# A change to a kernel

A Trainium2 kernel in Tile. Each change is traced through the code before it is run; then its result is given, and at the end why.

## The reference

~~~python
import jax, jax.numpy as jnp
from jax import lax
import numpy as np
D_MODEL = 1024
BATCH = 1
SEQ = 1024
DEPTH = 1
CHUNK = 64
MIX_WIDTH = D_MODEL
CONV_WIDTH = MIX_WIDTH // 2
RET_WIDTH = MIX_WIDTH - CONV_WIDTH
RET_HEADS = 4
RET_HEAD_DIM = RET_WIDTH // RET_HEADS
CONV_KERNEL = 31
D_FF = 4 * D_MODEL
ROPE_BASE = 10000.0
EPS = 1e-6
IN_WIDTH = 2 * CONV_WIDTH + 4 * RET_WIDTH
kernel_name = "hybrid_conv_retention_encoder"
def rms_norm(x, g):
    xf = x.astype(jnp.float32)
    y = xf * lax.rsqrt(jnp.mean(xf * xf, axis=-1, keepdims=True) + EPS)
    return (y * g.astype(jnp.float32)).astype(x.dtype)
def layer_norm(x, g, b):
    xf = x.astype(jnp.float32)
    mu = jnp.mean(xf, axis=-1, keepdims=True)
    var = jnp.mean(jnp.square(xf - mu), axis=-1, keepdims=True)
    y = (xf - mu) * lax.rsqrt(var + EPS)
    return (y * g.astype(jnp.float32) + b.astype(jnp.float32)).astype(x.dtype)
def conv_group(u, w_dw, b_dw, ln_g, ln_b):
    a, gate = jnp.split(u, 2, axis=-1)
    h = a * jax.nn.sigmoid(gate)
    h = lax.conv_general_dilated(
        h, w_dw[:, None, :], window_strides=(1,),
        padding=[(CONV_KERNEL - 1, 0)],
        dimension_numbers=("NWC", "WIO", "NWC"),
        feature_group_count=CONV_WIDTH) + b_dw
    h = layer_norm(h, ln_g, ln_b)
    return jax.nn.silu(h)
def rotary(x, cos, sin):
    x1, x2 = jnp.split(x, 2, axis=-1)
    c = cos[None, :, None, :]
    s = sin[None, :, None, :]
    return jnp.concatenate([x1 * c - x2 * s, x1 * s + x2 * c], axis=-1)
def chunk_retention(q, k, v):
    b, s, h, d = q.shape
    n = s // CHUNK
    dt = q.dtype
    q = q.reshape(b, n, CHUNK, h, d)
    k = k.reshape(b, n, CHUNK, h, d)
    v = v.reshape(b, n, CHUNK, h, d)
    log_gamma = jnp.log(1.0 - jnp.exp2(-5.0 - jnp.arange(h, dtype=jnp.float32)))
    idx = jnp.arange(CHUNK, dtype=jnp.float32)
    dist = jnp.abs(idx[:, None] - idx[None, :])
    d_intra = jnp.exp(log_gamma[:, None, None] * dist[None]).astype(dt)
    w_key = jnp.exp(log_gamma[:, None] * (CHUNK - 1 - idx)[None]).astype(dt)
    w_qry = jnp.exp(log_gamma[:, None] * (idx + 1.0)[None]).astype(dt)
    g_chunk = jnp.exp(log_gamma * CHUNK).astype(dt)[None, :, None, None]
    scores = jnp.einsum("bnihd,bnjhd->bnhij", q, k) * d_intra
    o_intra = jnp.einsum("bnhij,bnjhe->bnihe", scores, v)
    kv = jnp.einsum("bnjhd,hj,bnjhe->nbhde", k, w_key, v)
    def step(state, kv_c):
        return state * g_chunk + kv_c, state
    _, s_prev = lax.scan(step, jnp.zeros((b, h, d, d), dt), kv)
    o_inter = jnp.einsum("bnihd,hi,nbhde->bnihe", q, w_qry, s_prev)
    return (o_intra + o_inter).reshape(b, s, h, d)
def retention_group(q, k, v, g, norm_g, cos, sin):
    b, s, _ = q.shape
    q = rotary(q.reshape(b, s, RET_HEADS, RET_HEAD_DIM), cos, sin)
    k = rotary(k.reshape(b, s, RET_HEADS, RET_HEAD_DIM), cos, sin) * (RET_HEAD_DIM ** -0.5)
    v = v.reshape(b, s, RET_HEADS, RET_HEAD_DIM)
    o = chunk_retention(q, k, v)
    o = rms_norm(o, norm_g.reshape(RET_HEADS, RET_HEAD_DIM))
    return o.reshape(b, s, RET_WIDTH) * jax.nn.silu(g)
def setup_inputs(seed: int = 0) -> dict:
    key = jax.random.key(seed)
    ks = jax.random.split(key, 16)
    f32 = jnp.float32
    nrm = lambda k, shape, scale: jax.random.normal(k, shape, f32) * scale
    return {
        "x": nrm(ks[0], (BATCH, SEQ, D_MODEL), 1.0),
        "norm1_g": 1.0 + nrm(ks[1], (DEPTH, D_MODEL), 0.02),
        "w_in": nrm(ks[2], (DEPTH, D_MODEL, IN_WIDTH), D_MODEL ** -0.5),
        "conv_w": nrm(ks[3], (DEPTH, CONV_KERNEL, CONV_WIDTH), CONV_KERNEL ** -0.5),
        "conv_b": nrm(ks[4], (DEPTH, CONV_WIDTH), 0.02),
        "conv_ln_g": 1.0 + nrm(ks[5], (DEPTH, CONV_WIDTH), 0.02),
        "conv_ln_b": nrm(ks[6], (DEPTH, CONV_WIDTH), 0.02),
        "ret_norm_g": 1.0 + nrm(ks[7], (DEPTH, RET_WIDTH), 0.02),
        "w_out": nrm(ks[8], (DEPTH, MIX_WIDTH, D_MODEL), MIX_WIDTH ** -0.5),
        "norm2_g": 1.0 + nrm(ks[9], (DEPTH, D_MODEL), 0.02),
        "w_ff1": nrm(ks[10], (DEPTH, D_MODEL, D_FF), D_MODEL ** -0.5),
        "w_ff2": nrm(ks[11], (DEPTH, D_FF, D_MODEL), D_FF ** -0.5),
        "final_g": 1.0 + nrm(ks[12], (D_MODEL,), 0.02),
    }
def reference(x, norm1_g, w_in, conv_w, conv_b, conv_ln_g, conv_ln_b, ret_norm_g,
              w_out, norm2_g, w_ff1, w_ff2, final_g):
    s = x.shape[1]
    pos = jnp.arange(s, dtype=jnp.float32)
    inv_freq = ROPE_BASE ** (-jnp.arange(0, RET_HEAD_DIM, 2, dtype=jnp.float32) / RET_HEAD_DIM)
    ang = pos[:, None] * inv_freq[None, :]
    cos = jnp.cos(ang).astype(x.dtype)
    sin = jnp.sin(ang).astype(x.dtype)
    split_at = [2 * CONV_WIDTH + i * RET_WIDTH for i in range(4)]
    for l in range(DEPTH):
        h = rms_norm(x, norm1_g[l])
        u = h @ w_in[l]
        u_conv, q, k, v, g = jnp.split(u, split_at, axis=-1)
        a_out = conv_group(u_conv, conv_w[l], conv_b[l], conv_ln_g[l], conv_ln_b[l])
        b_out = retention_group(q, k, v, g, ret_norm_g[l], cos, sin)
        x = x + jnp.concatenate([a_out, b_out], axis=-1) @ w_out[l]
        h = rms_norm(x, norm2_g[l])
        x = x + jnp.square(jax.nn.relu(h @ w_ff1[l])) @ w_ff2[l]
    return rms_norm(x, final_g)
_first_inputs = setup_inputs
def setup_inputs(seed=0):
    import zlib
    import numpy as np
    out = dict(_first_inputs(seed))
    spreads = {}
    factors = {'norm1_g': 2.859,
     'conv_b': 15.958,
     'conv_ln_g': 46.488,
     'conv_ln_b': 52.475,
     'ret_norm_g': 20.415,
     'norm2_g': 10.484,
     'final_g': 8.263}
    for name, (base, spread) in spreads.items():
        noise = np.random.default_rng([zlib.crc32(name.encode()), seed]).standard_normal(out[name].shape)
        drawn = base * np.exp(spread * noise) if base else spread * noise
        out[name] = __import__('jax').numpy.asarray(drawn.astype(out[name].dtype))
    for name, factor in factors.items():
        out[name] = (out[name] * factor).astype(out[name].dtype)
    return out
_narrow_inputs = setup_inputs
def setup_inputs(seed=0):
    out = dict(_narrow_inputs(seed))
    wider = {'conv_ln_g': 4.18, 'conv_ln_b': 3.82, 'ret_norm_g': 3.73, 'final_g': 3.23}
    for name, times in wider.items():
        mean = out[name].mean()
        out[name] = (mean + times * (out[name] - mean)).astype(out[name].dtype)
    return out
_drawn_inputs = setup_inputs
def setup_inputs(seed=0):
    import zlib
    import numpy as np
    out = dict(_drawn_inputs(seed))
    spreads = {}
    factors = {}
    for name, (base, spread) in spreads.items():
        noise = np.random.default_rng([zlib.crc32(name.encode()), seed]).standard_normal(out[name].shape)
        drawn = base * np.exp(spread * noise) if base else spread * noise
        out[name] = __import__('jax').numpy.asarray(drawn.astype(out[name].dtype))
    for name, factor in factors.items():
        out[name] = (out[name] * factor).astype(out[name].dtype)
    return out
~~~

## The kernel

This version passes the check below.

~~~python
from contextlib import ExitStack, contextmanager
import concourse.bass as bass
import concourse.tile as tile
from concourse import mybir
from concourse.masks import make_identity
from concourse._compat import with_exitstack
F32 = mybir.dt.float32
F32R = mybir.dt.float32r
BF16 = mybir.dt.bfloat16
AF = mybir.ActivationFunctionType
ALU = mybir.AluOpType
PSUM = bass.MemoryType.PSUM
P = 128
D = 1024
S = 1024
CW = 512
H = 4
KT = 31
PAD = KT - 1
CHUNK = 64
FF = 4096
EPS = 1e-6
ND = D // P
NB = S // P
NC = CW // P
NF = FF // P
HALF = 512
GB = 2
NG = NB // GB
@with_exitstack
def hybrid_layer_kernel(
    ctx: ExitStack,
    tc: tile.TileContext,
    x: bass.AP,
    x_cols: bass.AP,
    w_in: bass.AP,
    w_out: bass.AP,
    w1: bass.AP,
    w2: bass.AP,
    vecs: bass.AP,
    final_g: bass.AP,
    trig: bass.AP,
    decay: bass.AP,
    out: bass.AP,
):
    nc = tc.nc
    pool = lambda name, bufs, **kw: ctx.enter_context(tc.tile_pool(name=name, bufs=bufs, **kw))
    const = pool("const", 1)
    blkp = pool("blkp", NB)
    wp = pool("wp", 13)
    rawp = pool("rawp", 2)
    cp = pool("cp", 7)
    sp = pool("sp", 11)
    tiny = pool("tiny", 8)
    ps = pool("ps", 4, space=PSUM)
    pr = pool("pr", 4, space=PSUM)
    @contextmanager
    def background():
        kept = tc.cur_priority
        tc.cur_priority = kept + 1_000_000
        yield
        tc.cur_priority = kept
    ident = const.tile([P, P], F32, name="ident")
    make_identity(nc, ident)
    mhalf = const.tile([P, H], F32, name="mhalf")
    nc.gpsimd.memset(mhalf, -0.5)
    eps1 = const.tile([P, 1], F32, name="eps1")
    nc.gpsimd.memset(eps1, EPS)
    minus1 = const.tile([P, 1], F32, name="minus1")
    nc.gpsimd.memset(minus1, -1.0)
    NV = vecs.shape[1]
    vec = const.tile([P, NV], F32, name="vec")
    o = 0
    cols = {}
    for nm, n in (("n1", ND), ("n2", ND), ("lg", NC), ("lb", NC), ("rg", NC), ("cb", NC), ("cw", NC * KT)):
        cols[nm] = o
        o += n
    col = lambda nm, i: vec[:, cols[nm] + i : cols[nm] + i + 1]
    trg = const.tile([P, 2, NB, 64], F32, name="trg")
    dec = const.tile([P, H * P + 2 * H], F32, name="dec")
    mask = dec[:, 0 : H * P].rearrange("p (h t) -> p h t", h=H)
    vdec = dec[:, H * P : H * P + H]
    oeps = dec[:, H * P + H : H * P + 2 * H]
    gblk = [(1.0 - 2.0 ** (-5 - h)) ** P for h in range(H)]
    ordered = {mybir.EngineType.PE, mybir.EngineType.Activation, mybir.EngineType.DVE}
    def load_raw(src, spare=False):
        if spare:
            raw = cp.tile(list(src.shape), F32, tag="c", name="raw")
        else:
            raw = rawp.tile(list(src.shape), F32, tag="raw", name="raw")
        nc.sync.dma_start(raw, src)
        return raw
    def split(raw, scales, on_dve=False):
        w = wp.tile([P, 2] + list(raw.shape[1:]), F32R, tag="w", name="w")
        if scales is None:
            nc.scalar.activation(w[:, 0], raw, AF.Copy)
            nc.vector.tensor_tensor(w[:, 1], raw, w[:, 0].bitcast(F32), ALU.subtract)
        else:
            for i, s in enumerate(scales):
                if on_dve:
                    nc.vector.tensor_scalar(w[:, 0, i], raw[:, i], s, None, ALU.mult)
                else:
                    nc.scalar.activation(w[:, 0, i], raw[:, i], AF.Copy, scale=s)
                nc.vector.scalar_tensor_tensor(
                    w[:, 1, i], raw[:, i], s, w[:, 0, i].bitcast(F32), ALU.mult, ALU.subtract
                )
        return w
    def load_split(src, scales):
        return split(load_raw(src), scales)
    def mm3(acc, lh, ll, rh, rl, first, last):
        nc.tensor.matmul(acc, lhsT=lh, rhs=rh, start=first, stop=False)
        nc.tensor.matmul(acc, lhsT=lh, rhs=rl, start=False, stop=False)
        nc.tensor.matmul(acc, lhsT=ll, rhs=rh, start=False, stop=last)
    def rstd_of(var, scale, n=1):
        m = tiny.tile([P, H], F32, tag="m", name="m")
        nc.gpsimd.tensor_scalar(m[:, :n], var, scale, EPS, ALU.mult, ALU.add)
        r = tiny.tile([P, H], F32, tag="r", name="r")
        nc.gpsimd.tensor_tensor(r[:, :n], m[:, :n], mhalf[:, :n], ALU.pow)
        return r
    def mean_sq(src):
        tr = sp.tile([P, D], BF16, tag="s", name="trash")
        ss = tiny.tile([P, 1], F32, tag="ss1", name="ss")
        nc.scalar.activation(tr, src, AF.Square, scale=D**-0.5, accum_out=ss)
        return ss
    class Columns:
        def __init__(self):
            self.tiles = {}
        def new(self, h):
            for g in range(2):
                for k in range(2):
                    self.tiles[h, g, k] = wp.tile([P, 4, HALF], F32R, tag="w", name="cols")
        def quad(self, g, k, t):
            return self.tiles[t // 4, g, k][:, :, (t % 4) * P : (t % 4 + 1) * P]
        def block(self, d, k, t):
            return self.quad(d // 4, k, t)[:, d % 4]
        def half(self, d, k, h):
            return self.tiles[h, d // 4, k][:, d % 4]
    def columns_of(src, dst, t):
        if t % 4 == 0:
            dst.new(t // 4)
        for g in range(2):
            pt = pr.tile([P, 4, P], F32, tag="r", name="pt")
            for i in range(4):
                d = 4 * g + i
                nc.tensor.transpose(out=pt[:, i], in_=src[:, d * P : (d + 1) * P], identity=ident)
            split_evac(pt, dst.quad(g, 0, t), dst.quad(g, 1, t))
    def split_evac(src, hi, lo):
        nc.scalar.activation(hi, src, AF.Copy)
        nc.vector.tensor_tensor(lo, src, hi.bitcast(F32), ALU.subtract)
    blk = [blkp.tile([P, 2, CW], F32, tag="blk", name=f"blk{b}") for b in range(NB)]
    flat = lambda b: blk[b].rearrange("p n e -> p (n e)")
    hT = Columns()
    n1_of = lambda i: [col("n1", 2 * i), col("n1", 2 * i + 1)]
    def chunk_w(c):
        return [load_split(w_in[c, i], n1_of(i)) for i in range(ND // 2)]
    def proj_tokens(w, b, acc, d, first, last):
        lh = hT.block(d, 0, b)
        ll = hT.block(d, 1, b)
        mm3(acc, lh, ll, w[d // 2][:, 0, d % 2], w[d // 2][:, 1, d % 2], first, last)
    def bank(i):
        if i % 2:
            return pr.tile([P, HALF], F32, tag="r", name="acc")
        return ps.tile([P, HALF], F32, tag="mm", name="acc")
    def proj_group(w, blocks, i=0):
        accs = [bank(i) for _ in blocks]
        for d in range(ND):
            for a, b in zip(accs, blocks):
                proj_tokens(w, b, a, d, d == 0, d == ND - 1)
        return accs
    r1 = {}
    def evac_v(b, acc):
        nc.vector.scalar_tensor_tensor(
            blk[b][:, 0].rearrange("p (h e) -> p h e", h=H),
            acc.rearrange("p (h e) -> p h e", h=H),
            r1[b],
            vdec.unsqueeze(2).broadcast_to([P, H, P]),
            ALU.mult,
            ALU.mult,
        )
    def load_cols(t, parts=1):
        raw = cp.tile([P, ND, P], F32, tag="c", name="xcol")
        n = ND // parts
        for i in range(parts):
            nc.sync.dma_start(raw[:, i * n : (i + 1) * n], x_cols[t, :, i * n : (i + 1) * n])
        return raw
    def split_cols(raw, t):
        if t % 4 == 0:
            hT.new(t // 4)
        for g in range(2):
            split_evac(raw[:, 4 * g : 4 * g + 4], hT.quad(g, 0, t), hT.quad(g, 1, t))
    def stats(t):
        xt = cp.tile([P, D], F32, tag="c", name="xt")
        nc.sync.dma_start(xt, x[t * P : (t + 1) * P, :])
        r1[t] = const.tile([P, 1], F32, name=f"r1_{t}")
        m = tiny.tile([P, 1], F32, tag="nmr", name="m1")
        nc.gpsimd.tensor_tensor(m, mean_sq(xt), eps1, ALU.add)
        nc.gpsimd.tensor_tensor(r1[t], m, mhalf[:, 0:1], ALU.pow)
    raws = [rawp.tile([P, 2, CW], F32, tag="raw", name="raw")]
    xc = [cp.tile([P, ND, P], F32, tag="c", name="xcol")]
    nc.sync.dma_start(xc[0][:, 0:4], x_cols[0, :, 0:4])
    nc.sync.dma_start(vec, vecs)
    nc.sync.dma_start(raws[0][:, 0], w_in[0, 0][:, 0])
    nc.sync.dma_start(raws[0][:, 1], w_in[0, 0][:, 1])
    nc.sync.dma_start(xc[0][:, 4:8], x_cols[0, :, 4:8])
    raws.append(load_raw(w_in[0, 1]))
    raws += [load_raw(w_in[0, i], spare=True) for i in range(2, 4)]
    xc.append(load_cols(1))
    nc.sync.dma_start(dec, decay)
    with tc.manual_schedule(engines=ordered):
        split_cols(xc[0], 0)
        wv = [split(raws[i], n1_of(i)) for i in range(ND // 2)]
        acc0 = bank(0)
        for d in range(ND):
            proj_tokens(wv, 0, acc0, d, d == 0, d == ND - 1)
        split_cols(xc[1], 1)
    stats(0)
    for t in range(1, 4):
        if t > 1:
            split_cols(xc[t], t)
        xc.append(load_cols(t + 1))
        stats(t)
        acc = bank(0)
        for d in range(ND):
            proj_tokens(wv, t, acc, d, d == 0, d == ND - 1)
        evac_v(t - 1, acc0)
        acc0 = acc
    evac_v(3, acc0)
    for t in range(4, NB):
        if t > 4:
            xc.append(load_cols(t))
        split_cols(xc[t], t)
        stats(t)
    for b, acc in zip(range(4, 8), proj_group(wv, range(4, 8))):
        evac_v(b, acc)
    nc.sync.dma_start(trg, trig)
    ones = const.tile([P, P], F32, name="ones")
    nc.gpsimd.memset(ones, 1.0)
    r1_row = []
    for h in range(2):
        pb = pr.tile([P, 4, P], F32, tag="r", name="pb")
        for i in range(4):
            diag = sp.tile([P, P], F32, tag="s", name="diag")
            nc.gpsimd.tensor_scalar(diag, ident, r1[4 * h + i], None, ALU.mult)
            nc.tensor.matmul(pb[:, i], lhsT=ones, rhs=diag, start=True, stop=True)
        row = sp.tile([P, HALF], F32, tag="s", name="row")
        nc.scalar.activation(row, pb.rearrange("p i t -> p (i t)"), AF.Copy)
        r1_row.append(row)
    glu = []
    wc = [chunk_w(1)]
    for c in range(2):
        w = wc[c]
        for j in range(2):
            if j == 1:
                if c == 0:
                    wc.append(chunk_w(2))
                else:
                    wk = chunk_w(3)
            accs = [bank(j) for _ in range(4)]
            for d in range(ND):
                for q in range(2):
                    lo = (2 * j + q) * P
                    for h in range(2):
                        mm3(
                            accs[2 * q + h],
                            w[d // 2][:, 0, d % 2, lo : lo + P],
                            w[d // 2][:, 1, d % 2, lo : lo + P],
                            hT.half(d, 0, h),
                            hT.half(d, 1, h),
                            d == 0,
                            d == ND - 1,
                        )
            g = cp.tile([P, PAD + S], F32, tag="c", name="glu")
            nc.gpsimd.memset(g[:, 0:PAD], 0.0)
            for h in range(2):
                zg = sp.tile([P, HALF], F32, tag="s", name="zg")
                nc.vector.tensor_tensor(zg, accs[2 + h], r1_row[h], ALU.mult)
                sg = sp.tile([P, HALF], F32, tag="s", name="sg")
                nc.scalar.activation(sg, zg, AF.Sigmoid)
                sr = sp.tile([P, HALF], F32, tag="s", name="sr")
                nc.gpsimd.tensor_tensor(sr, sg, r1_row[h], ALU.mult)
                nc.vector.tensor_tensor(
                    g[:, PAD + h * HALF : PAD + (h + 1) * HALF], accs[h], sr, ALU.mult
                )
            glu.append(g)
    ys = []
    with background():
        for c in range(NC):
            y = cp.tile([P, S], F32, tag="c", name="y")
            tap = lambda k: col("cw", c * KT + k)
            nc.vector.tensor_scalar(y, glu[c][:, 0:S], tap(0), col("cb", c), ALU.mult, ALU.add)
            for k in range(1, KT):
                nc.vector.scalar_tensor_tensor(y, glu[c][:, k : k + S], tap(k), y, ALU.mult, ALU.add)
            ys.append(y)
    def rotary(b, acc, dst):
        a4 = acc.rearrange("p (h k f) -> p h k f", h=H, k=2)
        t1 = sp.tile([P, CW], F32, tag="s", name="t1")
        t2 = sp.tile([P, H, 2, 64], F32, tag="s", name="t2")
        cos = trg[:, 0, b].unsqueeze(1).broadcast_to([P, 2 * H, 64])
        sin = trg[:, 1, b].unsqueeze(1).broadcast_to([P, H, 64])
        nc.vector.scalar_tensor_tensor(
            t1.rearrange("p (k f) -> p k f", f=64), acc.rearrange("p (k f) -> p k f", f=64), r1[b], cos, ALU.mult, ALU.mult
        )
        for k in range(2):
            nc.vector.scalar_tensor_tensor(t2[:, :, k], a4[:, :, 1 - k], r1[b], sin, ALU.mult, ALU.mult)
        t14 = t1.rearrange("p (h k f) -> p h k f", h=H, k=2)
        d4 = dst.rearrange("p (h k f) -> p h k f", h=H, k=2)
        nc.vector.tensor_tensor(d4[:, :, 0], t14[:, :, 0], t2[:, :, 0], ALU.subtract)
        nc.vector.tensor_tensor(d4[:, :, 1], t14[:, :, 1], t2[:, :, 1], ALU.add)
    w = wk
    for g in range(2):
        if g == 1:
            wq = chunk_w(4)
        for b, acc in zip(range(4 * g, 4 * g + 4), proj_group(w, range(4 * g, 4 * g + 4), g)):
            rotary(b, acc, blk[b][:, 1])
    state = [None]
    def rotated(b, acc):
        qr = sp.tile([P, CW], F32, tag="s", name="qr")
        rotary(b, acc, qr)
        return qr
    def retention(b, qr):
        v = blk[b][:, 0].rearrange("p (h e) -> p h e", h=H)
        k = blk[b][:, 1].rearrange("p (h e) -> p h e", h=H)
        pk = pr.tile([P, H, P], F32, tag="r", name="pk")
        for h in range(H):
            nc.tensor.transpose(out=pk[:, h], in_=k[:, h], identity=ident)
        kT = sp.tile([P, H, P], F32, tag="s", name="kT")
        nc.scalar.activation(kT, pk, AF.Copy)
        pq = pr.tile([P, H, P], F32, tag="r", name="pq")
        for h in range(H):
            nc.tensor.transpose(out=pq[:, h], in_=qr[:, h * P : (h + 1) * P], identity=ident)
        qT = sp.tile([P, H, P], F32, tag="s", name="qT")
        nc.scalar.activation(qT, pq, AF.Copy)
        psc = pr.tile([P, H, P], F32, tag="r", name="psc")
        for h in range(H):
            nc.tensor.matmul(psc[:, h], lhsT=kT[:, h], rhs=qT[:, h], start=True, stop=True)
        sT = sp.tile([P, H, P], F32, tag="s", name="sT")
        nc.vector.tensor_tensor(sT, psc, mask, ALU.mult)
        po = pr.tile([P, H, P], F32, tag="r", name="po")
        for h in range(H):
            nc.tensor.matmul(po[:, h], lhsT=sT[:, h], rhs=v[:, h], start=True, stop=state[0] is None)
            if state[0] is not None:
                nc.tensor.matmul(po[:, h], lhsT=qT[:, h], rhs=state[0][:, h], start=False, stop=True)
        if b < NB - 1:
            pkv = pr.tile([P, H, P], F32, tag="r", name="pkv")
            for h in range(H):
                nc.tensor.matmul(pkv[:, h], lhsT=k[:, h], rhs=v[:, h], start=True, stop=True)
            new = sp.tile([P, H, P], F32, tag="s", name="state")
            if state[0] is None:
                nc.scalar.activation(new, pkv, AF.Copy)
            else:
                for h in range(H):
                    nc.vector.scalar_tensor_tensor(
                        new[:, h], state[0][:, h], gblk[h], pkv[:, h], ALU.mult, ALU.add
                    )
            state[0] = new
        ss = tiny.tile([P, H], F32, tag="ss", name="sso")
        tr = sp.tile([P, H, P], BF16, tag="s", name="trash")
        for h in range(H):
            nc.scalar.activation(tr[:, h], po[:, h], AF.Square, scale=P**-0.5, accum_out=ss[:, h : h + 1])
        m = tiny.tile([P, H], F32, tag="m", name="mo")
        nc.gpsimd.tensor_tensor(m, ss, oeps, ALU.add)
        r = tiny.tile([P, H], F32, tag="r", name="ro")
        nc.gpsimd.tensor_tensor(r, m, mhalf, ALU.pow)
        for h in range(H):
            nc.scalar.activation(v[:, h], po[:, h], AF.Copy, scale=r[:, h : h + 1])
    waiting = []
    for g in range(NG):
        if g == NG - 1:
            wg = chunk_w(5)
        blocks = range(GB * g, GB * g + GB)
        accs = proj_group(wq, blocks)
        for b, qr in waiting:
            retention(b, qr)
        waiting = [(b, rotated(b, acc)) for b, acc in zip(blocks, accs)]
    def load_wo(first, scales):
        return [
            load_split(w_out[first + c].unsqueeze(1), [col("rg", c)] if scales else None) for c in range(NC)
        ]
    for g in range(NG):
        if g == NG - 1:
            wo = load_wo(NC, True)
        blocks = range(GB * g, GB * g + GB)
        accs = proj_group(wg, blocks)
        for b, qr in waiting:
            retention(b, qr)
        waiting = []
        for b, acc in zip(blocks, accs):
            sg = sp.tile([P, CW], F32, tag="s", name="sg")
            nc.scalar.activation(sg, acc, AF.Silu, scale=r1[b])
            nc.vector.tensor_tensor(blk[b][:, 0], blk[b][:, 0], sg, ALU.mult)
    def out_proj(wo, mh, ml):
        accs = []
        for n in range(2):
            acc = ps.tile([P, HALF], F32, tag="mm", name="acc")
            for c in range(NC):
                mm3(
                    acc, mh[:, c], ml[:, c],
                    wo[c][:, 0, 0, n * HALF : (n + 1) * HALF],
                    wo[c][:, 1, 0, n * HALF : (n + 1) * HALF],
                    c == 0, c == NC - 1,
                )
            accs.append(acc)
        return accs
    def split_tiles(src):
        mh = sp.tile([P, NC, P], F32R, tag="s", name="mh")
        ml = sp.tile([P, NC, P], F32R, tag="s", name="ml")
        split_evac(src, mh, ml)
        return mh, ml
    def ret_side(b):
        xr = [sp.tile([P, HALF], F32, tag="s", name="xr") for _ in range(2)]
        for n in range(2):
            nc.sync.dma_start(xr[n], x[b * P : (b + 1) * P, n * HALF : (n + 1) * HALF])
        pt = pr.tile([P, NC, P], F32, tag="r", name="pt")
        for c in range(NC):
            nc.tensor.transpose(out=pt[:, c], in_=blk[b][:, 0, c * P : (c + 1) * P], identity=ident)
        return split_tiles(pt), xr
    normed, sides = {}, {}
    def conv_norm(b):
        py = pr.tile([P, NC, P], F32, tag="r", name="py")
        for c in range(NC):
            nc.tensor.transpose(out=py[:, c], in_=ys[c][:, b * P : (b + 1) * P], identity=ident)
        st = tiny.tile([P, 6], F32, tag="st", name="st")
        nc.vector.bn_stats(st, py.rearrange("p c e -> p (c e)"))
        mv = tiny.tile([P, 2], F32, tag="mv", name="mv")
        nc.vector.bn_aggr(mv, st)
        r = rstd_of(mv[:, 1:2], 1.0)
        yn = sp.tile([P, CW], F32, tag="s", name="yn")
        nmr = tiny.tile([P, 1], F32, tag="nmr", name="nmr")
        nc.gpsimd.tensor_scalar(nmr, mv[:, 0:1], r[:, 0:1], -1.0, ALU.mult, ALU.mult)
        nc.scalar.activation(
            yn, py.rearrange("p c e -> p (c e)"), AF.Identity, bias=nmr[:, 0:1], scale=r[:, 0:1]
        )
        normed[b] = yn
    def conv_side(b):
        yn = normed.pop(b)
        pt = pr.tile([P, NC, P], F32, tag="r", name="pt")
        for c in range(NC):
            nc.tensor.transpose(out=pt[:, c], in_=yn[:, c * P : (c + 1) * P], identity=ident)
        a = sp.tile([P, NC, P], F32, tag="s", name="a")
        for c in range(NC):
            nc.scalar.activation(a[:, c], pt[:, c], AF.Silu, bias=col("lb", c), scale=col("lg", c))
        sides[b] = split_tiles(a)
    rsides = {}
    for b in range(2):
        rsides[b] = ret_side(b)
    for b in range(NB):
        if b + 2 < NB:
            rsides[b + 2] = ret_side(b + 2)
        if b == NB - 2:
            woa = load_wo(0, False)
        if b >= NB - 3:
            conv_norm(b - (NB - 3))
        if b >= NB - 2:
            conv_side(b - (NB - 2))
        (mh, ml), xr = rsides.pop(b)
        for n, acc in enumerate(out_proj(wo, mh, ml)):
            nc.vector.tensor_tensor(blk[b][:, n], acc, xr[n], ALU.add)
    h2T = Columns()
    r2 = {}
    for b in range(NB):
        if b + 3 < NB:
            conv_norm(b + 3)
        if b + 2 < NB:
            conv_side(b + 2)
        if b >= 1:
            columns_of(flat(b - 1), h2T, b - 1)
        for n, acc in enumerate(out_proj(woa, *sides.pop(b))):
            nc.vector.tensor_tensor(blk[b][:, n], acc, blk[b][:, n], ALU.add)
        r2[b] = const.tile([P, 1], F32, name=f"r2_{b}")
        m = tiny.tile([P, 1], F32, tag="nmr", name="m2")
        nc.gpsimd.tensor_tensor(m, mean_sq(flat(b)), eps1, ALU.add)
        nc.gpsimd.tensor_tensor(r2[b], m, minus1, ALU.pow)
    hid = {}
    def load_split1(f):
        return split(load_raw(w1[f]), [col("n2", d) for d in range(ND)])
    def ff1_half(f, w, h):
        acc = pr.tile([P, HALF], F32, tag="r", name="acc1")
        for d in range(ND):
            mm3(
                acc, w[:, 0, d], w[:, 1, d],
                h2T.half(d, 0, h),
                h2T.half(d, 1, h),
                d == 0, d == ND - 1,
            )
        rl = sp.tile([P, HALF], F32, tag="s", name="rl")
        nc.scalar.activation(rl, acc, AF.Relu)
        sq = sp.tile([P, HALF], F32, tag="s", name="sq")
        nc.vector.scalar_tensor_tensor(sq, acc, 0.0, rl, ALU.max, ALU.mult)
        hi, lo = hid[f]
        sl = slice(h * HALF, (h + 1) * HALF)
        split_evac(sq, hi[:, sl], lo[:, sl])
    def new_hid(f):
        hid[f] = (
            cp.tile([P, S], F32R, tag="c", name="hid_h"),
            cp.tile([P, S], F32R, tag="c", name="hid_l"),
        )
    def ff1(f):
        w = load_split1(f)
        new_hid(f)
        for h in range(2):
            ff1_half(f, w, h)
    fg = [sp.tile([P, HALF], F32, tag="s", name="fg") for _ in range(2)]
    for n in range(2):
        nc.sync.dma_start(fg[n], final_g[n * HALF : (n + 1) * HALF].partition_broadcast(P))
    def ff2_piece(w, fs, b, lo, hi):
        acc = ps.tile([P, hi - lo], F32, tag="mm", name="acc2")
        for i, f in enumerate(fs):
            h, l = hid[f]
            mm3(
                acc, h[:, b * P : (b + 1) * P], l[:, b * P : (b + 1) * P],
                w[i][:, 0, 0, lo:hi],
                w[i][:, 1, 0, lo:hi],
                i == 0, i == len(fs) - 1,
            )
        xb = flat(b)[:, lo:hi]
        nc.vector.scalar_tensor_tensor(xb, acc, r2[b], xb, ALU.mult, ALU.add)
        return xb
    def w2_of(fs):
        return [load_split(w2[f].unsqueeze(1), None) for f in fs]
    def ff2(fs):
        w = w2_of(fs)
        for b in range(NB):
            for n in range(2):
                ff2_piece(w, fs, b, n * HALF, (n + 1) * HALF)
    def store(b, r, x0=None):
        for n in range(2):
            ot = sp.tile([P, HALF], F32, tag="s", name="ot")
            if n == 0 and x0 is not None:
                nc.scalar.activation(ot, x0, AF.Copy, scale=r)
            else:
                nc.vector.scalar_tensor_tensor(ot, blk[b][:, n], r, fg[n], ALU.mult, ALU.mult)
            nc.sync.dma_start(out[b * P : (b + 1) * P, n * HALF : (n + 1) * HALF], ot)
    def ff2_last(fs):
        w = w2_of(fs)
        rs = []
        for b in range(NB):
            last = b == NB - 1
            cuts = [0, HALF, D - HALF // 2, D] if last else [0, HALF, D]
            var = eps1
            for i, (lo, hi) in enumerate(zip(cuts, cuts[1:])):
                xb = ff2_piece(w, fs, b, lo, hi)
                tr = sp.tile([P, HALF], BF16, tag="s", name="trash")
                ss = tiny.tile([P, 1], F32, tag="ss1", name="ss")
                nc.scalar.activation(tr[:, : hi - lo], xb, AF.Square, scale=D**-0.5, accum_out=ss)
                more = tiny.tile([P, 1], F32, tag="nmr", name="var")
                nc.gpsimd.tensor_tensor(more, var, ss, ALU.add)
                var = more
                if i == 0 and b > 0:
                    store(b - 1, rs[b - 1])
                if last and i == 0:
                    x0 = sp.tile([P, HALF], F32, tag="s", name="x0")
                    nc.gpsimd.tensor_tensor(x0, xb, fg[0], ALU.mult)
            r = tiny.tile([P, 1], F32, tag="r1", name="r")
            nc.gpsimd.tensor_tensor(r, var, mhalf[:, 0:1], ALU.pow)
            rs.append(r)
        store(NB - 1, r, x0)
    ws = [load_split1(f) for f in range(2)]
    for f in range(2):
        new_hid(f)
    for h in range(2):
        for f in range(2):
            ff1_half(f, ws[f], h)
            if h == 0:
                if f == 0:
                    columns_of(flat(NB - 1), h2T, NB - 1)
    cuts = [0] + list(range(3, NF - 3, 2)) + [NF - 3, NF]
    groups = [list(range(a, b)) for a, b in zip(cuts, cuts[1:])]
    for f in groups[0][2:]:
        ff1(f)
    for i, fs in enumerate(groups[:-1]):
        nxt = groups[i + 1]
        if i > 0:
            ff1(nxt[0])
        ff2(fs)
        for f in nxt[i > 0 :]:
            ff1(f)
    ff2_last(groups[-1])
def _constants():
    import numpy as np
    e = -np.arange(0, P, 2, dtype=np.float64) / P
    inv = (10000.0**e).astype(np.float32)
    ang = (np.arange(S, dtype=np.float32)[:, None] * inv[None, :]).astype(np.float32).astype(np.float64)
    trig = np.stack([np.cos(ang), np.sin(ang)]).astype(np.float32)
    trig = trig.reshape(2, NB, P, 64).transpose(2, 0, 1, 3)
    lg = np.log(1.0 - 2.0 ** (-5.0 - np.arange(H)))
    i = np.arange(P, dtype=np.float64)
    s, t = i[:, None], i[None, :]
    d = np.where(s // CHUNK == t // CHUNK, np.abs(t - s), t - s)
    seen = (s // CHUNK) <= (t // CHUNK)
    dec = np.zeros((P, H * P + 2 * H))
    for h in range(H):
        dec[:, h * P : (h + 1) * P] = np.where(seen, np.exp(lg[h] * (d - (P - 1 - s) - (t + 1))), 0.0)
        dec[:, H * P + h] = np.exp(lg[h] * (P - 1 - i))
        dec[:, H * P + H + h] = EPS * P * np.exp(-2.0 * lg[h] * (i + 1))
    return np.ascontiguousarray(trig), dec.astype(np.float32)
def kernel(x, norm1_g, w_in, conv_w, conv_b, conv_ln_g, conv_ln_b, ret_norm_g, w_out, norm2_g, w_ff1, w_ff2, final_g):
    import numpy as np
    import concourse.bacc as bacc
    from concourse.bass_utils import run_bass_kernel_spmd as run
    pcol = lambda v: np.asarray(v).reshape(-1, P).T
    wi = np.asarray(w_in)[0]
    q0 = 2 * CW
    chunks = [wi[:, q0 + 2 * CW : q0 + 3 * CW]]
    for c in range(2):
        for_a = [wi[:, (2 * c + j) * P : (2 * c + j + 1) * P] for j in range(2)]
        for_g = [wi[:, CW + (2 * c + j) * P : CW + (2 * c + j + 1) * P] for j in range(2)]
        chunks.append(np.concatenate([for_a[0], for_g[0], for_a[1], for_g[1]], axis=1))
    chunks += [wi[:, q0 + CW : q0 + 2 * CW], wi[:, q0 : q0 + CW], wi[:, q0 + 3 * CW : q0 + 4 * CW]]
    trig, decay = _constants()
    cw = np.asarray(conv_w)[0].T.reshape(NC, P, KT).transpose(1, 0, 2).reshape(P, NC * KT)
    arrays = {
        "x": np.asarray(x)[0],
        "x_cols": np.asarray(x)[0].reshape(NB, P, ND, P).transpose(0, 3, 2, 1),
        "w_in": np.stack(chunks).reshape(6, ND // 2, 2, P, CW).transpose(0, 1, 3, 2, 4),
        "w_out": np.asarray(w_out)[0].reshape(2 * NC, P, D),
        "w1": np.asarray(w_ff1)[0].reshape(ND, P, NF, P).transpose(2, 1, 0, 3),
        "w2": np.asarray(w_ff2)[0].reshape(NF, P, D),
        "vecs": np.concatenate(
            [pcol(norm1_g), pcol(norm2_g), pcol(conv_ln_g), pcol(conv_ln_b), pcol(ret_norm_g), pcol(conv_b), cw], axis=1
        ),
        "final_g": np.asarray(final_g),
        "trig": trig,
        "decay": decay,
    }
    nc = bacc.Bacc("TRN2", target_bir_lowering=False, num_devices=1)
    ins, args = {}, []
    for name, a in arrays.items():
        a = np.ascontiguousarray(a)
        ins[f"in_{name}_dram"] = a
        args.append(nc.dram_tensor(f"in_{name}_dram", a.shape, mybir.dt.from_np(a.dtype), kind="ExternalInput").ap())
    args.append(nc.dram_tensor("out_0_dram", (S, D), F32, kind="ExternalOutput").ap())
    with tile.TileContext(nc) as tc:
        hybrid_layer_kernel(tc, *args)
    r = run(nc, [ins], core_ids=[0])
    return r.results[0]["out_0_dram"].reshape(1, S, D)
~~~

## The check

Each version is built for the chip and then run in the instruction-level simulator with its race detector on. The run must end, and the outputs must be finite and agree with the reference within bounds. A version can fail by a data race, a semaphore race, a deadlock, NaN or inf, wrong values, a read of memory that it has not written, or a refusal by the build. The simulator fills memory that was never written with NaN and refuses most reads of bytes that still belong to an earlier tile. Tile gives a tile its slot at its first write; tiles of one tag take their slots in the order in which the code first writes them, while other ready work may be reordered; a deadlock over slots is found when the kernel is built.

## Change 1, to the kernel above

~~~diff
--- before.py
+++ after.py
@@ -27,6 +27,7 @@
 HALF = 512
 GB = 2
 NG = NB // GB
+QUOTA = (11, 11, 11, 17, 34, 22, 18)
 @with_exitstack
 def hybrid_layer_kernel(
     ctx: ExitStack,
@@ -77,11 +78,10 @@
         o += n
     col = lambda nm, i: vec[:, cols[nm] + i : cols[nm] + i + 1]
     trg = const.tile([P, 2, NB, 64], F32, name="trg")
-    dec = const.tile([P, H * P + 2 * H], F32, name="dec")
+    dec = const.tile([P, H * P + 2 * NB * H], F32, name="dec")
     mask = dec[:, 0 : H * P].rearrange("p (h t) -> p h t", h=H)
-    vdec = dec[:, H * P : H * P + H]
-    oeps = dec[:, H * P + H : H * P + 2 * H]
-    gblk = [(1.0 - 2.0 ** (-5 - h)) ** P for h in range(H)]
+    vdec = dec[:, H * P : H * P + NB * H].rearrange("p (b h) -> p b h", b=NB)
+    oeps = dec[:, H * P + NB * H :].rearrange("p (b h) -> p b h", b=NB)
     ordered = {mybir.EngineType.PE, mybir.EngineType.Activation, mybir.EngineType.DVE}
     def load_raw(src, spare=False):
         if spare:
@@ -107,10 +107,11 @@
         return w
     def load_split(src, scales):
         return split(load_raw(src), scales)
+    pe_log, tap_log = [], []
     def mm3(acc, lh, ll, rh, rl, first, last):
         nc.tensor.matmul(acc, lhsT=lh, rhs=rh, start=first, stop=False)
         nc.tensor.matmul(acc, lhsT=lh, rhs=rl, start=False, stop=False)
-        nc.tensor.matmul(acc, lhsT=ll, rhs=rh, start=False, stop=last)
+        pe_log.append(nc.tensor.matmul(acc, lhsT=ll, rhs=rh, start=False, stop=last))
     def rstd_of(var, scale, n=1):
         m = tiny.tile([P, H], F32, tag="m", name="m")
         nc.gpsimd.tensor_scalar(m[:, :n], var, scale, EPS, ALU.mult, ALU.add)
@@ -150,9 +151,8 @@
     blk = [blkp.tile([P, 2, CW], F32, tag="blk", name=f"blk{b}") for b in range(NB)]
     flat = lambda b: blk[b].rearrange("p n e -> p (n e)")
     hT = Columns()
-    n1_of = lambda i: [col("n1", 2 * i), col("n1", 2 * i + 1)]
     def chunk_w(c):
-        return [load_split(w_in[c, i], n1_of(i)) for i in range(ND // 2)]
+        return [load_split(w_in[c, i], None) for i in range(ND // 2)]
     def proj_tokens(w, b, acc, d, first, last):
         lh = hT.block(d, 0, b)
         ll = hT.block(d, 1, b)
@@ -173,7 +173,7 @@
             blk[b][:, 0].rearrange("p (h e) -> p h e", h=H),
             acc.rearrange("p (h e) -> p h e", h=H),
             r1[b],
-            vdec.unsqueeze(2).broadcast_to([P, H, P]),
+            vdec[:, b].unsqueeze(2).broadcast_to([P, H, P]),
             ALU.mult,
             ALU.mult,
         )
@@ -183,11 +183,13 @@
         for i in range(parts):
             nc.sync.dma_start(raw[:, i * n : (i + 1) * n], x_cols[t, :, i * n : (i + 1) * n])
         return raw
-    def split_cols(raw, t):
-        if t % 4 == 0:
+    def split_cols(raw, t, ds=range(ND)):
+        if t % 4 == 0 and ds[0] == 0:
             hT.new(t // 4)
-        for g in range(2):
-            split_evac(raw[:, 4 * g : 4 * g + 4], hT.quad(g, 0, t), hT.quad(g, 1, t))
+        for d in ds:
+            hi, lo = hT.block(d, 0, t), hT.block(d, 1, t)
+            nc.scalar.activation(hi, raw[:, d], AF.Copy, scale=col("n1", d))
+            nc.vector.scalar_tensor_tensor(lo, raw[:, d], col("n1", d), hi.bitcast(F32), ALU.mult, ALU.subtract)
     def stats(t):
         xt = cp.tile([P, D], F32, tag="c", name="xt")
         nc.sync.dma_start(xt, x[t * P : (t + 1) * P, :])
@@ -207,8 +209,10 @@
     xc.append(load_cols(1))
     nc.sync.dma_start(dec, decay)
     with tc.manual_schedule(engines=ordered):
-        split_cols(xc[0], 0)
-        wv = [split(raws[i], n1_of(i)) for i in range(ND // 2)]
+        split_cols(xc[0], 0, range(4))
+        wv = [split(raws[0], None)]
+        split_cols(xc[0], 0, range(4, 8))
+        wv += [split(raws[i], None) for i in range(1, ND // 2)]
         acc0 = bank(0)
         for d in range(ND):
             proj_tokens(wv, 0, acc0, d, d == 0, d == ND - 1)
@@ -245,7 +249,7 @@
         row = sp.tile([P, HALF], F32, tag="s", name="row")
         nc.scalar.activation(row, pb.rearrange("p i t -> p (i t)"), AF.Copy)
         r1_row.append(row)
-    glu = []
+    glu, marks = [], []
     wc = [chunk_w(1)]
     for c in range(2):
         w = wc[c]
@@ -282,14 +286,17 @@
                     g[:, PAD + h * HALF : PAD + (h + 1) * HALF], accs[h], sr, ALU.mult
                 )
             glu.append(g)
+            marks.append(len(pe_log))
     ys = []
     with background():
         for c in range(NC):
             y = cp.tile([P, S], F32, tag="c", name="y")
             tap = lambda k: col("cw", c * KT + k)
-            nc.vector.tensor_scalar(y, glu[c][:, 0:S], tap(0), col("cb", c), ALU.mult, ALU.add)
+            nc.scalar.activation(y, glu[c][:, 0:S], AF.Identity, bias=col("cb", c), scale=tap(0))
             for k in range(1, KT):
-                nc.vector.scalar_tensor_tensor(y, glu[c][:, k : k + S], tap(k), y, ALU.mult, ALU.add)
+                tap_log.append(
+                    nc.vector.scalar_tensor_tensor(y, glu[c][:, k : k + S], tap(k), y, ALU.mult, ALU.add)
+                )
             ys.append(y)
     def rotary(b, acc, dst):
         a4 = acc.rearrange("p (h k f) -> p h k f", h=H, k=2)
@@ -312,7 +319,9 @@
             wq = chunk_w(4)
         for b, acc in zip(range(4 * g, 4 * g + 4), proj_group(w, range(4 * g, 4 * g + 4), g)):
             rotary(b, acc, blk[b][:, 1])
+    marks.append(len(pe_log))
     state = [None]
+    pstate = pr.tile([P, H, P], F32, tag="r", name="pstate")
     def rotated(b, acc):
         qr = sp.tile([P, CW], F32, tag="s", name="qr")
         rotary(b, acc, qr)
@@ -341,24 +350,18 @@
             if state[0] is not None:
                 nc.tensor.matmul(po[:, h], lhsT=qT[:, h], rhs=state[0][:, h], start=False, stop=True)
         if b < NB - 1:
-            pkv = pr.tile([P, H, P], F32, tag="r", name="pkv")
             for h in range(H):
-                nc.tensor.matmul(pkv[:, h], lhsT=k[:, h], rhs=v[:, h], start=True, stop=True)
-            new = sp.tile([P, H, P], F32, tag="s", name="state")
-            if state[0] is None:
-                nc.scalar.activation(new, pkv, AF.Copy)
-            else:
-                for h in range(H):
-                    nc.vector.scalar_tensor_tensor(
-                        new[:, h], state[0][:, h], gblk[h], pkv[:, h], ALU.mult, ALU.add
-                    )
-            state[0] = new
+                nc.tensor.matmul(
+                    pstate[:, h], lhsT=k[:, h], rhs=v[:, h], start=b == 0, stop=b == NB - 2, skip_group_check=True
+                )
+            state[0] = sp.tile([P, H, P], F32, tag="s", name="state")
+            nc.scalar.activation(state[0], pstate, AF.Copy)
         ss = tiny.tile([P, H], F32, tag="ss", name="sso")
         tr = sp.tile([P, H, P], BF16, tag="s", name="trash")
         for h in range(H):
             nc.scalar.activation(tr[:, h], po[:, h], AF.Square, scale=P**-0.5, accum_out=ss[:, h : h + 1])
         m = tiny.tile([P, H], F32, tag="m", name="mo")
-        nc.gpsimd.tensor_tensor(m, ss, oeps, ALU.add)
+        nc.gpsimd.tensor_tensor(m, ss, oeps[:, b], ALU.add)
         r = tiny.tile([P, H], F32, tag="r", name="ro")
         nc.gpsimd.tensor_tensor(r, m, mhalf, ALU.pow)
         for h in range(H):
@@ -372,6 +375,7 @@
         for b, qr in waiting:
             retention(b, qr)
         waiting = [(b, rotated(b, acc)) for b, acc in zip(blocks, accs)]
+    marks.append(len(pe_log))
     def load_wo(first, scales):
         return [
             load_split(w_out[first + c].unsqueeze(1), [col("rg", c)] if scales else None) for c in range(NC)
@@ -440,6 +444,7 @@
         for c in range(NC):
             nc.scalar.activation(a[:, c], pt[:, c], AF.Silu, bias=col("lb", c), scale=col("lg", c))
         sides[b] = split_tiles(a)
+    marks.append(len(pe_log))
     rsides = {}
     for b in range(2):
         rsides[b] = ret_side(b)
@@ -455,6 +460,20 @@
         (mh, ml), xr = rsides.pop(b)
         for n, acc in enumerate(out_proj(wo, mh, ml)):
             nc.vector.tensor_tensor(blk[b][:, n], acc, xr[n], ALU.add)
+    marks.append(len(pe_log))
+    i = 0
+    for (a, b), n in zip(zip(marks, marks[1:]), QUOTA):
+        for j in range(n):
+            if i < len(tap_log):
+                pe = pe_log[min(a + (b - a) * j // n, len(pe_log) - 1)]
+                tc.add_manual_dep(
+                    tap_log[i].ins if hasattr(tap_log[i], "ins") else tap_log[i],
+                    (pe.ins if hasattr(pe, "ins") else pe).name,
+                    mybir.DependencyInfo(mybir.DependencyClass.NoSync, mybir.DependencyReason.DATA),
+                    reason="VectorE's time goes to the matmuls first",
+                )
+            i += 1
+    print("marks", marks, i)
     h2T = Columns()
     r2 = {}
     for b in range(NB):
@@ -587,11 +606,12 @@
     s, t = i[:, None], i[None, :]
     d = np.where(s // CHUNK == t // CHUNK, np.abs(t - s), t - s)
     seen = (s // CHUNK) <= (t // CHUNK)
-    dec = np.zeros((P, H * P + 2 * H))
+    dec = np.zeros((P, H * P + 2 * NB * H))
     for h in range(H):
         dec[:, h * P : (h + 1) * P] = np.where(seen, np.exp(lg[h] * (d - (P - 1 - s) - (t + 1))), 0.0)
-        dec[:, H * P + h] = np.exp(lg[h] * (P - 1 - i))
-        dec[:, H * P + H + h] = EPS * P * np.exp(-2.0 * lg[h] * (i + 1))
+        for b in range(NB):
+            dec[:, H * P + b * H + h] = np.exp(lg[h] * (P - 1 - i - P * b))
+            dec[:, H * P + (NB + b) * H + h] = EPS * P * np.exp(-2.0 * lg[h] * (P * b + i + 1))
     return np.ascontiguousarray(trig), dec.astype(np.float32)
 def kernel(x, norm1_g, w_in, conv_w, conv_b, conv_ln_g, conv_ln_b, ret_norm_g, w_out, norm2_g, w_ff1, w_ff2, final_g):
     import numpy as np
~~~

### Trace

1. The hunks, in order.
 - `QUOTA` has seven numbers.
 - `dec` grows to 512 + 64 columns; `vdec` and `oeps` become `[P, 8, 4]` views; `gblk` goes.
 - `mm3` logs its third matmul in `pe_log`.
 - `chunk_w` splits `w_in` unscaled; `split_cols` applies the `n1` column per `d` instead.
 - `evac_v` reads `vdec[:, b]`.
 - The first manual schedule interleaves the two halves of `split_cols` with the first weight split.
 - `marks` records log lengths; tap 0 of the convolution moves to ScalarE; the other taps go in `tap_log`.
 - `pstate`, tag "r" of `pr`, replaces the per-block `pkv` and the VectorE recurrence; each state is a ScalarE copy of it.
 - `oeps[:, b]` replaces `oeps`.
 - `add_manual_dep` ties taps to matmuls.
 - `_constants` writes decay tables per block.

2. Is the table laid out as the views read it? The host writes `vdec` at 512 + 4b + h and `oeps` at 512 + 32 + 4b + h. For b=7, h=3 these are 543 and 575, and the tile is 576 wide. The views use the same order, and `nc.sync.dma_start(dec, decay)` fills every column before `evac_v`. Growth is 56 floats, 224 bytes per partition.

3. Does moving `n1` preserve the projection? The contraction index d·128+p is the partition of both operands, so scaling x_cols row p by `col("n1", d)` equals scaling that row of w_in. `hi` is the scaled value rounded to F32R and `lo` is scaled minus `hi`. All projection weights use `chunk_w` or `split(raws[i], None)`, and every use of `hT` expects the factor once. `vec` is loaded before its first use. With `ds=range(4, 8)` the guard `ds[0] == 0` avoids a second `hT.new`. This closes.

4. Does any decay entry overflow? Head 0 has lg = -0.03175. At b=7, i=127, `vdec` holds exp(0.03175·896), about 2e12. `oeps` at the last row is about 1.28e-4·exp(65), about 2e24. Squares of `po` are near e^65 times data, below 3e38. Finite.

5. Does `pstate` exhaust the four "r" slots? It takes its slot at its first write, in `retention(0)`, after pk, pq, psc and po. pk is released by the `kT` copy, so a slot comes free. It then stays held until the copy at b=6, leaving three for pk, pq, psc, po of later blocks; each is released by an evacuation that needs nothing later in the tag, apart from `po`, whose last read waits on `tiny` work and on the `pstate` matmuls that read `v`. The projections of these loops use `bank(0)`, the "mm" tag. No cycle over slots.

6. What do the start flags do in `pstate`? The tile is `[P, 4, 128]` fp32, 2 KiB, exactly one bank. The lines are `pstate[:, h], lhsT=k[:, h], rhs=v[:, h], start=b == 0`. The Trainium skill's PSUM page states that a starting matmul clears the written-bits of the whole 2 KiB bank over the quadrants it writes, leaving data alone, and that a later matmul without the flag overwrites where the bit is clear.
 Trip b=0: h=0 clears the bank and sets columns 0–127. h=1 clears the bank again and sets 128–255. h=2 and h=3 do the same. After h=3 only columns 384–511 have bits set; the data of all four heads is present, so the copy after b=0 is right.
 Trip b=1, start False: h=0, 1, 2 find clear bits and overwrite, losing kv_0; h=3 adds. From here all bits are set.
 Trips b=2 to b=6 accumulate for every head. So heads 0–2 lack block 0's contribution in every state from the second on. `skip_group_check=True` silences a check on groups; it does not alter the bits. `po` avoids this because each head's accumulating matmul directly follows its own start.

7. How large is that loss? Block 2 should still see block 0 with one extra factor gamma^128: 0.017 for head 0, 0.133 for head 1, 0.366 for head 2. Head 2's output in blocks 2 and 3 changes by a sizeable fraction, and it is multiplied by a large `ret_norm_g`. That is well above rounding.

8. Is the rescaled recurrence itself consistent? Previously the state used at block b was the sum over b' of gamma^(128(b-1-b')) kv. Now kv_b' carries gamma^(-128 b'), so the plain sum is gamma^(-128(b-1)) times the old state. The intra-block part multiplies the unchanged `mask` by `v` carrying gamma^(-128 b), so it is gamma^(-128 b) times its old value. At b=1 the intra part is scaled by gamma^-128 while the state, kv_0 with b'=0, is unscaled. The two summands in `po` differ by gamma^128: the inter part is 0.017 of its due for head 0 and about 0.61 for head 3. The mask hunk line is untouched, so nothing compensates. `oeps` follows the intra scale, and the row norm cannot repair a mismatch within the sum. This is a second error, present from block 1 in all heads.

9. Can the manual edges close a cycle? `marks` gets four entries from the glu loop and four later, eight in all, giving seven intervals; the quotas sum to 124 for 120 taps, so 4 indices are skipped by the guard. Tap 119 is j=13 of the last interval: 64 logged matmuls, index 46, inside out_proj of b=5. `conv_norm(0)` needs that tap, but out_proj(5) needs only `wo` and `rsides[5]`, whose tiles precede it. Taps in earlier intervals are tied to projection matmuls that never read `ys`. The edges are NoSync; no cycle shows. Tap 0 on ScalarE with pointer bias and scale reads only `glu` and `vec`, and the taps follow by data dependence through `y`.

10. Weighing: slots, tables and edges show nothing stopping the build or the run, and values stay finite. Two certain numeric faults stand on every schedule: the start flags that drop kv_0 for heads 0–2, and the gamma^128 mismatch between the two parts of `po`. The forecast is finite outputs that disagree with the reference.

Verdict before the run: it gives wrong values (chance of passing: 3 in 100).

### Result

The version gave wrong values.

~~~text
output 0 (1, 1024, 1024): relative error 2.357e-01 (under 2e-2 is asked for); farthest at (0, 772, 625): 6.30512809753418 for -11.419082641601562
~~~

## Trying a fix

Steps 6 and 8 found both faults behind the relative error 2.357e-01, whose farthest row 772 lies in block 6. `pstate` needs one start for its bank, and `po` needs equal scales; the tables are the cheapest place, with `oeps` following the mask.

~~~diff
--- before.py
+++ after.py
@@ -353,5 +353,5 @@
             for h in range(H):
                 nc.tensor.matmul(
-                    pstate[:, h], lhsT=k[:, h], rhs=v[:, h], start=b == 0, stop=b == NB - 2, skip_group_check=True
+                    pstate[:, h], lhsT=k[:, h], rhs=v[:, h], start=b == 0 and h == 0, stop=b == NB - 2, skip_group_check=True
                 )
             state[0] = sp.tile([P, H, P], F32, tag="s", name="state")
@@ -609,8 +609,8 @@
     dec = np.zeros((P, H * P + 2 * NB * H))
     for h in range(H):
-        dec[:, h * P : (h + 1) * P] = np.where(seen, np.exp(lg[h] * (d - (P - 1 - s) - (t + 1))), 0.0)
+        dec[:, h * P : (h + 1) * P] = np.where(seen, np.exp(lg[h] * (d + s - t)), 0.0)
         for b in range(NB):
             dec[:, H * P + b * H + h] = np.exp(lg[h] * (P - 1 - i - P * b))
-            dec[:, H * P + (NB + b) * H + h] = EPS * P * np.exp(-2.0 * lg[h] * (P * b + i + 1))
+            dec[:, H * P + (NB + b) * H + h] = EPS * P * np.exp(-2.0 * lg[h] * (P * b + i + 1 - P))
     return np.ascontiguousarray(trig), dec.astype(np.float32)
 def kernel(x, norm1_g, w_in, conv_w, conv_b, conv_ln_g, conv_ln_b, ret_norm_g, w_out, norm2_g, w_ff1, w_ff2, final_g):
~~~

Head 0 clears the bank once; heads 1 to 3 overwrite on clear bits, and all four add from b=1. Both parts of `po` then carry gamma^(127 - 128b - t), and `oeps` carries its square, so the norm cancels it. Values stay finite. No tile or slot changes. The remaining risk is that the four first matmuls, over disjoint columns, rely on queue order; they become ready together, so program order is likely. Chance of passing: 88 in 100.

The patched version passed the check.

The run confirms that the three edited lines together give finite, agreeing outputs; the patched version was not run on a chip. Neither the start flag nor the pair of table lines was tested alone. The patch cures both faults and gives up no part of the change: `pstate`, its ScalarE copies and the per-block tables stay. Another place to mend the scale is the state copy, with a factor per head.

## Why change 1 failed

Two rules decide the case, as steps 6 and 8 found. Summands of one accumulator need one scale, which is arithmetic in the code. A starting matmul clears the written-bits of its whole bank, which the Trainium skill's PSUM page states.

Before the change neither could bite. `gblk[h]` decayed the state once per block, so it matched the unchanged mask. `pkv` was a fresh tile in each block and was read out before any further matmul added to it, so cleared bits cost nothing.

A chip would give wrong values too, since both faults lie in the program's arithmetic and flags.

The trace in hindsight. The forecast before the first run was right. Steps 6 and 8 decided it and hold. The result settles the doubts of steps 5 and 9: the run ended, so no slot deadlock or cycle of edges occurred. For step 4 it shows that no inf or NaN reached the output. The patched version has neither numeric fault and passed. How much of the 2.357e-01 each fault makes was not run.

To carry over. When a decayed recurrence becomes a plain PSUM sum with rescaled inputs, work out the power of gamma on every summand that meets in one accumulator, the untouched mask included. When several heads share one PSUM bank across blocks, check that no matmul starts a group in that bank and those quadrants while another head there still has sums to add to.
